# Prompt-side HGRN recurrence: head pipeline deepened from two stages to three, with state updates and output copies moved one step later

A Trainium2 kernel in raw Bass, reviewed for correctness before it was run.

## The reference

~~~python
import math
import jax, jax.numpy as jnp
from jax import lax
import numpy as np
D_MODEL = 1024
BATCH = 1
SEQ = 512
DEPTH = 2
DEC_BATCH = 8
DEC_SEQ = 1
PAST_LEN = 2048
PAGE_SIZE = 128
N_MIXERS = 2
NSA_HEADS = 16
NSA_KV_HEADS = 4
HEAD_DIM = 64
NSA_GROUP = NSA_HEADS // NSA_KV_HEADS
NSA_Q = NSA_HEADS * HEAD_DIM
NSA_KV = NSA_KV_HEADS * HEAD_DIM
NSA_IN = NSA_Q + 6 * NSA_KV + 3 * NSA_HEADS
BLOCK = 64
TOP_BLOCKS = 16
N_LOCAL_BLOCKS = 2
WINDOW = 512
QUERY_BLOCK = 16
FORCE_SCORE = 1e4
HGRN_HEADS = 8
HGRN_DK = D_MODEL // HGRN_HEADS
HGRN_DV = D_MODEL // HGRN_HEADS
HGRN_CHUNK = 64
N_BUCKETS = 32
MAX_DISTANCE = 1024
D_FF = ((8 * D_MODEL + 3 * 256 - 1) // (3 * 256)) * 256
N_NSA = (DEPTH + 1) // 2
N_HGRN = DEPTH // 2
kernel_name = "nsa_hgrn2_hybrid_step"
def rms_norm(x, w, eps=1e-6):
    xf = x.astype(jnp.float32)
    y = xf * lax.rsqrt(jnp.mean(xf * xf, axis=-1, keepdims=True) + eps)
    return (y * w.astype(jnp.float32)).astype(x.dtype)
def t5_bucket(dist):
    n = jnp.maximum(dist, 0)
    max_exact = N_BUCKETS // 2
    nf = jnp.maximum(n, 1).astype(jnp.float32)
    large = max_exact + (jnp.log(nf / max_exact) / math.log(MAX_DISTANCE / max_exact)
                         * (N_BUCKETS - max_exact)).astype(jnp.int32)
    large = jnp.minimum(large, N_BUCKETS - 1)
    return jnp.where(n < max_exact, n, large)
def masked_softmax(s, mask):
    s = jnp.where(mask, s.astype(jnp.float32), -jnp.inf)
    m = jnp.max(s, axis=-1, keepdims=True)
    m = jnp.where(jnp.isfinite(m), m, 0.0)
    e = jnp.exp(s - m)
    d = jnp.sum(e, axis=-1, keepdims=True)
    return e / jnp.where(d > 0, d, 1.0)
def compress_blocks(rows, pe, w1, w2):
    b, l, g, d = rows.shape
    z = rows.reshape(b, l // BLOCK, BLOCK, g, d) + pe[None, None, :, None, :]
    z = jnp.transpose(z, (0, 1, 3, 2, 4)).reshape(b, l // BLOCK, g, BLOCK * d)
    return jax.nn.silu(z @ w1) @ w2
def to_key_blocks(rows):
    b, l, g, d = rows.shape
    return jnp.transpose(rows.reshape(b, l // BLOCK, BLOCK, g, d), (0, 3, 1, 2, 4))
def nsa_split(h):
    b, t, _ = h.shape
    q = h[..., :NSA_Q].reshape(b, t, NSA_HEADS, HEAD_DIM)
    kv = h[..., NSA_Q:NSA_Q + 6 * NSA_KV].reshape(b, t, 3, 2, NSA_KV_HEADS, HEAD_DIM)
    gates = h[..., NSA_Q + 6 * NSA_KV:].reshape(b, t, 3, NSA_HEADS)
    return q, kv, gates
def nsa_attend(q, qpos, kc, vc, ks_blk, vs_blk, kw, vw, kwpos, gate_logits, rel_bias):
    b, t = q.shape[0], q.shape[1]
    G, R = NSA_KV_HEADS, NSA_GROUP
    scale = HEAD_DIM ** -0.5
    qg = q.reshape(b, t, G, R, HEAD_DIM)
    tab = rel_bias.reshape(N_BUCKETS, G, R)
    nb = kc.shape[1]
    blk = jnp.arange(nb)
    dist_c = qpos[:, None] - ((blk + 1) * BLOCK - 1)[None, :]
    bias_c = jnp.transpose(tab[t5_bucket(dist_c)], (2, 3, 0, 1))
    s_c = jnp.einsum('btgrd,bngd->bgrtn', qg, kc) * scale + bias_c
    p_c = masked_softmax(s_c, dist_c >= 0)
    o_c = jnp.einsum('bgrtn,bngd->btgrd', p_c, vc)
    imp = jnp.sum(p_c, axis=2)
    started = (blk * BLOCK)[None, :] <= qpos[:, None]
    cur = (qpos // BLOCK)[:, None]
    forced = started & ((blk[None, :] == 0) | (blk[None, :] > cur - N_LOCAL_BLOCKS))
    score = jnp.where(forced, FORCE_SCORE, jnp.where(dist_c >= 0, imp, -jnp.inf))
    top_val, top_idx = lax.top_k(score, min(TOP_BLOCKS, nb))
    gather = jax.vmap(jax.vmap(lambda kb, ib: kb[ib]))
    k_sel = gather(ks_blk, top_idx)
    v_sel = gather(vs_blk, top_idx)
    tok = top_idx[..., None] * BLOCK + jnp.arange(BLOCK)
    dist_s = qpos[None, None, :, None, None] - tok
    n_sel = top_idx.shape[-1] * BLOCK
    mask_s = ((top_val > -jnp.inf)[..., None] & (dist_s >= 0)).reshape(b, G, 1, t, n_sel)
    bias_s = tab[t5_bucket(dist_s), jnp.arange(G)[None, :, None, None, None]]
    bias_s = jnp.moveaxis(bias_s.reshape(b, G, t, n_sel, R), -1, 2)
    s_s = jnp.einsum('btgrd,bgtjd->bgrtj', qg, k_sel.reshape(b, G, t, n_sel, HEAD_DIM)) * scale + bias_s
    p_s = masked_softmax(s_s, mask_s)
    o_s = jnp.einsum('bgrtj,bgtjd->btgrd', p_s, v_sel.reshape(b, G, t, n_sel, HEAD_DIM))
    dist_w = qpos[:, None] - kwpos[None, :]
    mask_w = (dist_w >= 0) & (dist_w < WINDOW) & (kwpos[None, :] >= 0)
    bias_w = jnp.transpose(tab[t5_bucket(dist_w)], (2, 3, 0, 1))
    s_w = jnp.einsum('btgrd,bsgd->bgrts', qg, kw) * scale + bias_w
    p_w = masked_softmax(s_w, mask_w)
    o_w = jnp.einsum('bgrts,bsgd->btgrd', p_w, vw)
    gts = jax.nn.sigmoid(gate_logits.astype(jnp.float32)).reshape(b, t, 3, G, R, 1)
    o = gts[:, :, 0] * o_c + gts[:, :, 1] * o_s + gts[:, :, 2] * o_w
    return o.reshape(b, t, NSA_Q).astype(q.dtype)
def nsa_prompt(x, w_in, w_out, cmp_pe, cmp_w1, cmp_w2, rel_bias):
    b, s, _ = x.shape
    q, kv, gl = nsa_split(x @ w_in)
    kv_c, kv_s, kv_w = kv[:, :, 0], kv[:, :, 1], kv[:, :, 2]
    kc = compress_blocks(kv_c[:, :, 0], cmp_pe[0], cmp_w1[0], cmp_w2[0])
    vc = compress_blocks(kv_c[:, :, 1], cmp_pe[1], cmp_w1[1], cmp_w2[1])
    ks_blk = to_key_blocks(kv_s[:, :, 0])
    vs_blk = to_key_blocks(kv_s[:, :, 1])
    kw_pad = jnp.pad(kv_w, ((0, 0), (WINDOW, 0), (0, 0), (0, 0), (0, 0)))
    def query_block(i):
        q0 = i * QUERY_BLOCK
        qb = lax.dynamic_slice_in_dim(q, q0, QUERY_BLOCK, axis=1)
        gb = lax.dynamic_slice_in_dim(gl, q0, QUERY_BLOCK, axis=1)
        kwb = lax.dynamic_slice_in_dim(kw_pad, q0, WINDOW + QUERY_BLOCK, axis=1)
        qpos = q0 + jnp.arange(QUERY_BLOCK)
        kwpos = q0 - WINDOW + jnp.arange(WINDOW + QUERY_BLOCK)
        return nsa_attend(qb, qpos, kc, vc, ks_blk, vs_blk, kwb[:, :, 0], kwb[:, :, 1], kwpos, gb, rel_bias)
    o = lax.map(query_block, jnp.arange(s // QUERY_BLOCK))
    o = jnp.moveaxis(o, 0, 1).reshape(b, s, NSA_Q)
    win_buf = min(WINDOW, PAST_LEN)
    tail = kv_w[:, max(s - win_buf, 0):]
    if s < win_buf:
        tail = jnp.pad(tail, ((0, 0), (win_buf - s, 0), (0, 0), (0, 0), (0, 0)))
    return o @ w_out, kv_c, kv_s, tail
def nsa_sample(x, cache_cmp, cache_slc, win_state, page_table, w_in, w_out, cmp_pe, cmp_w1, cmp_w2, rel_bias):
    b, t, _ = x.shape
    q, kv, gl = nsa_split(x @ w_in)
    kv_c, kv_s, kv_w = kv[:, :, 0], kv[:, :, 1], kv[:, :, 2]
    pad = (-(PAST_LEN + t)) % BLOCK
    def full_rows(cache, new):
        past = cache[page_table].reshape(b, -1, *cache.shape[2:])
        rows = jnp.concatenate([past, new], axis=1)
        return jnp.pad(rows, ((0, 0), (0, pad), (0, 0), (0, 0), (0, 0)))
    fc = full_rows(cache_cmp, kv_c)
    fs = full_rows(cache_slc, kv_s)
    kc = compress_blocks(fc[:, :, 0], cmp_pe[0], cmp_w1[0], cmp_w2[0])
    vc = compress_blocks(fc[:, :, 1], cmp_pe[1], cmp_w1[1], cmp_w2[1])
    ks_blk = to_key_blocks(fs[:, :, 0])
    vs_blk = to_key_blocks(fs[:, :, 1])
    kw_all = jnp.concatenate([win_state, kv_w], axis=1)
    win_buf = win_state.shape[1]
    qpos = PAST_LEN + jnp.arange(t)
    kwpos = PAST_LEN - win_buf + jnp.arange(win_buf + t)
    o = nsa_attend(q, qpos, kc, vc, ks_blk, vs_blk, kw_all[:, :, 0], kw_all[:, :, 1], kwpos, gl, rel_bias)
    return o @ w_out, kv_c, kv_s, kw_all[:, t:]
def hgrn_chunk(S0, q, k, v, log_f):
    G = jnp.cumsum(log_f, axis=2)
    c = q.shape[2]
    causal = jnp.tril(jnp.ones((c, c), dtype=bool))
    diff = G[:, :, :, None, :] - G[:, :, None, :, :]
    decay = jnp.exp(jnp.where(causal[:, :, None], diff, -jnp.inf))
    attn = jnp.sum(q[:, :, :, None, :] * k[:, :, None, :, :] * decay, axis=-1)
    o = jnp.einsum('bhtk,bhkv->bhtv', q * jnp.exp(G), S0) + jnp.einsum('bhts,bhsv->bhtv', attn, v)
    G_last = G[:, :, -1, :]
    S = jnp.exp(G_last)[..., None] * S0 + jnp.einsum('bhsk,bhsv->bhkv', k * jnp.exp(G_last[:, :, None, :] - G), v)
    return o, S
def hgrn_recurrence(q, k, v, log_f, S0):
    b, h, t, _ = q.shape
    c = HGRN_CHUNK if t % HGRN_CHUNK == 0 else t
    n = t // c
    def split(a):
        return jnp.moveaxis(a.reshape(b, h, n, c, a.shape[-1]), 2, 0)
    def step(S, inp):
        o, S = hgrn_chunk(S, *inp)
        return S, o
    S_final, o = lax.scan(step, S0, (split(q), split(k), split(v), split(log_f)))
    return jnp.moveaxis(o, 0, 2).reshape(b, h, t, -1), S_final
def hgrn_mixer(x, S0, w_in, w_out, norm_w, lb):
    b, t, _ = x.shape
    hq, hf, hi, hg = jnp.split((x @ w_in).astype(jnp.float32), 4, axis=-1)
    def heads(a):
        return jnp.transpose(a.reshape(b, t, HGRN_HEADS, -1), (0, 2, 1, 3))
    f = lb + (1.0 - lb) * jax.nn.sigmoid(hf)
    o, S = hgrn_recurrence(heads(jax.nn.silu(hq)), heads(1.0 - f), heads(hi), heads(jnp.log(f)),
                           S0.astype(jnp.float32))
    o = rms_norm(jnp.transpose(o, (0, 2, 1, 3)), norm_w).reshape(b, t, D_MODEL)
    o = o * jax.nn.sigmoid(hg)
    return o.astype(x.dtype) @ w_out, S
def swiglu(x, w_gu, w_down):
    a, g = jnp.split(x @ w_gu, 2, axis=-1)
    return (jax.nn.silu(a) * g) @ w_down
def setup_inputs(seed: int = 0) -> dict:
    key = jax.random.key(seed)
    ks = jax.random.split(key, 24)
    n_pages = PAST_LEN // PAGE_SIZE
    n_used = DEC_BATCH * n_pages
    pool = n_used + (n_used + 3) // 4
    win_buf = min(WINDOW, PAST_LEN)
    nrm = jax.random.normal
    f32 = jnp.float32
    page_table = jax.random.permutation(ks[0], pool)[:n_used].reshape(DEC_BATCH, n_pages).astype(jnp.int32)
    return {
        "x_prompt": nrm(ks[1], (BATCH, SEQ, D_MODEL), f32),
        "x_sample": nrm(ks[2], (DEC_BATCH, DEC_SEQ, D_MODEL), f32),
        "cache_cmp_kv": nrm(ks[3], (N_NSA, pool, PAGE_SIZE, 2, NSA_KV_HEADS, HEAD_DIM), f32),
        "cache_slc_kv": nrm(ks[4], (N_NSA, pool, PAGE_SIZE, 2, NSA_KV_HEADS, HEAD_DIM), f32),
        "state_win_kv": nrm(ks[5], (N_NSA, DEC_BATCH, win_buf, 2, NSA_KV_HEADS, HEAD_DIM), f32),
        "state_hgrn": 0.5 * nrm(ks[6], (N_HGRN, DEC_BATCH, HGRN_HEADS, HGRN_DK, HGRN_DV), f32),
        "page_table": page_table,
        "norm_w": 1.0 + 0.05 * nrm(ks[7], (DEPTH, 4, D_MODEL), f32),
        "nsa_w_in": nrm(ks[8], (N_NSA, D_MODEL, NSA_IN), f32) * D_MODEL ** -0.5,
        "nsa_w_out": nrm(ks[9], (N_NSA, NSA_Q, D_MODEL), f32) * NSA_Q ** -0.5,
        "nsa_cmp_pe": 0.1 * nrm(ks[10], (N_NSA, 2, BLOCK, HEAD_DIM), f32),
        "nsa_cmp_w1": nrm(ks[11], (N_NSA, 2, BLOCK * HEAD_DIM, HEAD_DIM), f32) * (BLOCK * HEAD_DIM) ** -0.5,
        "nsa_cmp_w2": nrm(ks[12], (N_NSA, 2, HEAD_DIM, HEAD_DIM), f32) * HEAD_DIM ** -0.5,
        "rel_bias": 0.5 * nrm(ks[13], (N_BUCKETS, NSA_HEADS), f32),
        "hgrn_w_in": nrm(ks[14], (N_HGRN, D_MODEL, 4 * D_MODEL), f32) * D_MODEL ** -0.5,
        "hgrn_w_out": nrm(ks[15], (N_HGRN, D_MODEL, D_MODEL), f32) * D_MODEL ** -0.5,
        "hgrn_norm_w": 1.0 + 0.05 * nrm(ks[16], (N_HGRN, HGRN_DV), f32),
        "hgrn_lb_logits": nrm(ks[17], (DEPTH, HGRN_HEADS * HGRN_DK), f32),
        "ffn_w_gu": nrm(ks[18], (DEPTH, D_MODEL, 2 * D_FF), f32) * D_MODEL ** -0.5,
        "ffn_w_down": nrm(ks[19], (DEPTH, D_FF, D_MODEL), f32) * D_FF ** -0.5,
    }
def reference(x_prompt, x_sample, cache_cmp_kv, cache_slc_kv, state_win_kv, state_hgrn, page_table,
              norm_w, nsa_w_in, nsa_w_out, nsa_cmp_pe, nsa_cmp_w1, nsa_cmp_w2, rel_bias,
              hgrn_w_in, hgrn_w_out, hgrn_norm_w, hgrn_lb_logits, ffn_w_gu, ffn_w_down):
    lb_all = jnp.cumsum(jax.nn.softmax(hgrn_lb_logits.astype(jnp.float32), axis=0), axis=0)
    lb_all = lb_all - lb_all[0]
    hp, hs = x_prompt, x_sample
    p_cmp, p_slc, p_win, p_hgrn = [], [], [], []
    s_cmp, s_slc, s_win, s_hgrn = [], [], [], []
    for layer in range(DEPTH):
        j = layer // N_MIXERS
        nw = norm_w[layer]
        xp, xs = rms_norm(hp, nw[0]), rms_norm(hs, nw[0])
        if layer % N_MIXERS == 0:
            mp, c_p, sl_p, w_p = nsa_prompt(xp, nsa_w_in[j], nsa_w_out[j], nsa_cmp_pe[j], nsa_cmp_w1[j],
                                            nsa_cmp_w2[j], rel_bias)
            ms, c_s, sl_s, w_s = nsa_sample(xs, cache_cmp_kv[j], cache_slc_kv[j], state_win_kv[j], page_table,
                                            nsa_w_in[j], nsa_w_out[j], nsa_cmp_pe[j], nsa_cmp_w1[j],
                                            nsa_cmp_w2[j], rel_bias)
            p_cmp.append(c_p); p_slc.append(sl_p); p_win.append(w_p)
            s_cmp.append(c_s); s_slc.append(sl_s); s_win.append(w_s)
        else:
            S0 = jnp.zeros((hp.shape[0], HGRN_HEADS, HGRN_DK, HGRN_DV), jnp.float32)
            mp, S_p = hgrn_mixer(xp, S0, hgrn_w_in[j], hgrn_w_out[j], hgrn_norm_w[j], lb_all[layer])
            ms, S_s = hgrn_mixer(xs, state_hgrn[j], hgrn_w_in[j], hgrn_w_out[j], hgrn_norm_w[j], lb_all[layer])
            p_hgrn.append(S_p); s_hgrn.append(S_s)
        hp = hp + rms_norm(mp, nw[1])
        hs = hs + rms_norm(ms, nw[1])
        hp = hp + rms_norm(swiglu(rms_norm(hp, nw[2]), ffn_w_gu[layer], ffn_w_down[layer]), nw[3])
        hs = hs + rms_norm(swiglu(rms_norm(hs, nw[2]), ffn_w_gu[layer], ffn_w_down[layer]), nw[3])
    return (hp, hs, jnp.stack(p_cmp), jnp.stack(p_slc), jnp.stack(p_win), jnp.stack(p_hgrn),
            jnp.stack(s_cmp), jnp.stack(s_slc), jnp.stack(s_win), jnp.stack(s_hgrn))
_drawn_inputs = setup_inputs
def setup_inputs(seed=0):
    import zlib
    import numpy as np
    out = dict(_drawn_inputs(seed))
    spreads = {}
    factors = {}
    for name, (base, spread) in spreads.items():
        noise = np.random.default_rng([zlib.crc32(name.encode()), seed]).standard_normal(out[name].shape)
        drawn = base * np.exp(spread * noise) if base else spread * noise
        out[name] = __import__('jax').numpy.asarray(drawn.astype(out[name].dtype))
    for name, factor in factors.items():
        out[name] = (out[name] * factor).astype(out[name].dtype)
    return out
~~~

## The kernel before

This version passed the check below.

Parts that the change does not touch are left out, as marked.

~~~python
from contextlib import ExitStack
import numpy as np
import concourse.bass as bass
from concourse import mybir
F32 = mybir.dt.float32
F32R = mybir.dt.float32r
I32 = mybir.dt.int32
ALU = mybir.AluOpType
ACT = mybir.ActivationFunctionType
AX = mybir.AxisListType.X
P = 128
D_MODEL = 1024
KC = D_MODEL // P
SEQ = 512
NB = 8
T = SEQ + NB
TH = T // 2
TILES = SEQ // P
PAST = 2048
PAGES = PAST // P
POOL = 160
HEADS, KVH, HD = 16, 4, 64
GP = KVH // 2
REP = HEADS // KVH
BLOCK = 64
NBLK = PAST // BLOCK
PBLK = SEQ // BLOCK
WIN = 512
N_BUCKETS = 32
MAX_DISTANCE = 1024
D_FF = 2816
FF = D_FF // P
HH = 8
NSA_UNITS = 21
HGRN_UNITS = 32
EPS = 1e-6
NEG = -1e30
FLOOR = -1e20
Q_U, CK_U, CV_U, SK_U, SV_U, WK_U, WV_U, GATE_U = 0, 8, 10, 12, 14, 16, 18, 20
RING = 4
SUBK = 11
SKEW = SEQ + P
LEVELS = [64, 32, 16, 8, 4, 2]
class Seq:
# ... lines 45 to 50 left out
    def wait(self, n=None):
        self.eng.wait_ge(self.sem, self.base + (self.n if n is None else n))
    def link(self, ins):
        self(ins)
        self.wait()
class Core:
    def __init__(self, nc, ctx):
        self.nc = nc
        sb = lambda n, s, d=F32: ctx.enter_context(nc.sbuf_tensor(n, s, d))
        sem = lambda n: ctx.enter_context(nc.semaphore(n))
# ... lines 61 to 76 left out
def load_tile(eng, c, w, s, index, kcs):
    dst = c.ring[:, s, 0:kcs * P]
    src = w[bass.ds(index, 1)] if not isinstance(index, int) else w[index:index + 1]
    eng.dma_start(dst, src.rearrange("o p n -> p (o n)")).then_inc(c.loaded[s], 16)
def load_pages(eng, c, dst, src, first, count, loaded):
    def one(x):
        page = eng.value_load(c.pages[0:1, bass.ds(x + first, 1)], min_val=0, max_val=POOL - 1)
        eng.dma_start(dst[:, bass.ds(x, 1), :].rearrange("p o n -> p (o n)"),
                      src[bass.ds(page, 1)].rearrange("o p n -> p (o n)")).then_inc(loaded, 16)
    if count < 8:
        for x in range(count):
# ... lines 88 to 92 left out
def linear(c, name, w, n_units, subs, kcs, src, evac, nxt, scale=None, beside=None, norm=None):
# ... lines 94 to 99 left out
    with ExitStack() as ctx:
        ps = [ctx.enter_context(nc.psum_tensor(f"{name}_ps{j}", [P, 2, 512], F32)) for j in range(per)]
        wh = ctx.enter_context(nc.sbuf_tensor(f"{name}_w_hi", [P, 2, kcs * P], F32R))
        wl = ctx.enter_context(nc.sbuf_tensor(f"{name}_w_lo", [P, 2, kcs * P], F32R))
        if cut_here:
            xh, xl = [ctx.enter_context(nc.sbuf_tensor(f"{name}_x_{n}", [P, kcs, T], F32R)) for n in ("hi", "lo")]
            x_hi, x_lo = [nc.alloc_semaphore(f"{name}_x_{n}_cut") for n in ("hi", "lo")]
# ... lines 107 to 110 left out
        if norm is not None:
            summed, inverse, rooted, scaled, squared, added, own_done = [nc.alloc_semaphore(f"{name}_{n}") for n in
                ("token_sums", "inverse_means", "roots", "scaled", "squares", "squares_added", "chain")]
            x_new = [nc.alloc_semaphore(f"{name}_x_new{j}") for j in range(2)]
        block = ctx.enter_context(nc.Block())
        def rounds(eng, cut, first_done=None, tail=None):
            def step(i, s):
                if cut is not None:
                    cut(i, s)
# ... lines 120 to 164 left out
        def _(act):
            def cut(i, s):
                act.wait_ge(c.loaded[s], i * 16 + 16 * base_load[s])
                slot_free(act, i, s)
                act.activation(wh[:, s % 2, :], c.ring[:, s, 0:kcs * P], ACT.Copy).then_inc(c.hi_cut[s], 1)
            def cut_source():
                if post is not None:
                    root(1)
                for k in range(kcs):
                    if post is not None:
                        act.wait_ge(x_new[k % 2], k // 2 + 1)
                    act.activation(xh[:, k, :], src[:, k, :], ACT.Copy,
                                   scale=1.0 if scale is None else scale[:, k:k + 1]).then_inc(x_hi, 1)
                    if norm is not None:
                        if k >= 2:
# ... lines 180 to 186 left out
        def _(dve):
# ... lines 188 to 210 left out
            def update(k):
# ... lines 212 to 215 left out
                if k % 2 == 0:
                    dve.wait_ge(scaled, k + 1)
                    dve.tensor_tensor(src[:, k, :], src[:, k, :], y[:, 0, :], ALU.add).then_inc(x_new[0], 1)
                    dve.wait_ge(x_new[0], k // 2 + 1)
            def tail():
# ... lines 221 to 236 left out
        def _(pool):
            if post is not None:
                for k in range(1, kcs, 2):
                    pool.wait_ge(scaled, k + 1)
                    pool.tensor_tensor(src[:, k, :], src[:, k, :], y[:, 1, :], ALU.add).then_inc(x_new[1], 1)
                    pool.wait_ge(x_new[1], k // 2 + 1)
            rounds(pool, None)
# ... lines 244 to 284 left out
    for s in range(RING):
        c.done[s] += loops + (s < rest)
        c.loads[s] += loops - 1 + (s < rest) + (nxt is not None)
        if s < per:
            c.freed[s] += loops + (s < rest // subs)
def evac_scaled(c, dst, per=RING):
    def evac(eng, ps, j, i, ready):
        if eng is not c.nc.vector or j is None:
# ... lines 293 to 301 left out
def evac_swiglu(c, Hh, Hl, a_t, g_t, sems):
# ... lines 303 to 331 left out
    return evac
def evac_squares(c, dst, sq, ssq, sems, per):
    squared, added = sems
    base_free = list(c.freed)
    def evac(eng, ps, j, i, ready):
# ... lines 337 to 340 left out
        if eng is c.nc.scalar:
            ready(eng, j, i)
            out = pairs(dst[:, i * per + j, :]) if isinstance(i, int) else \
                dst[:, bass.ds(i * per + j, 1), :].rearrange("p o (h t) -> p (o h) t", h=2)
            eng.activation(out, ps[j][:, :, 0:TH], ACT.Copy).then_inc(c.psum_free[j], 1)
        if eng is c.nc.vector:
            eng.wait_ge(c.psum_free[j], i + (base_free[j] + 1))
# ... lines 348 to 351 left out
            eng.wait_ge(squared, i * per + (j + 1))
            eng.tensor_tensor(ssq[:, :], ssq[:, :], sq[:, :], ALU.add).then_inc(added, 1)
    return evac
def norm_step(c, name, ssq, post):
    pre = False
    nc = c.nc
    with ExitStack() as ctx:
        sem = lambda n: nc.alloc_semaphore(f"{name}_{n}")
# ... lines 360 to 362 left out
        ps = [ctx.enter_context(nc.psum_tensor(f"{name}_ps{j}", [P, 2, 512], F32)) for j in range(2)]
        sq = ctx.enter_context(nc.sbuf_tensor(f"{name}_squares", [P, 2, T], F32))
        y = ctx.enter_context(nc.sbuf_tensor(f"{name}_scaled", [P, 2, T], F32))
# ... lines 366 to 380 left out
        def _(act):
# ... lines 382 to 384 left out
            if pre:
                for k in range(KC):
# ... lines 387 to 390 left out
                    act.activation(sq[:, k % 2, :], c.X[:, k, :], ACT.Square).then_inc(squared, 1)
                act.wait_ge(mean_in, 2 if post is not None else 1)
                act.activation(c.rstd[:, :], c.rstd[:, :], ACT.Sqrt).then_inc(rooted, 1)
        @block.gpsimd
        def _(pool):
            if post is not None:
                for k in range(1, KC, 2):
                    pool.wait_ge(scaled, k + 1)
                    pool.tensor_tensor(c.X[:, k, :], c.X[:, k, :], y[:, 1, :], ALU.add).then_inc(x_new[1], 1)
                    pool.wait_ge(x_new[1], k // 2 + 1)
        @block.vector
        def _(dve):
# ... lines 403 to 406 left out
            if post is not None:
# ... lines 408 to 410 left out
                for k in range(KC):
# ... lines 412 to 415 left out
                    if k % 2 == 0:
                        dve.wait_ge(scaled, k + 1)
                        dve.tensor_tensor(c.X[:, k, :], c.X[:, k, :], y[:, 0, :], ALU.add).then_inc(x_new[0], 1)
                        dve.wait_ge(x_new[0], k // 2 + 1)
            if pre:
                dve.wait_ge(added, KC)
                inverse_mean(1)
PAGES_A_CHUNK = 32
def compress(c, HT, d, rows, first_in, kcT, kcBD, vcS, v_rep):
    nc = c.nc
    CH = PAGES_A_CHUNK
    NCH = NB * PAGES // CH
    with ExitStack() as ctx:
        sem = lambda n: nc.alloc_semaphore(f"cmp_{n}")
        sb = lambda n, s: ctx.enter_context(nc.sbuf_tensor(f"cmp_{n}", s, F32))
        w1 = sb("w1", [P, 2, BLOCK // 2, P])
        free = sb("small", [P, 1786])
        HN = NB * PAGES * 4 + 2 * PBLK
# ... lines 434 to 438 left out
        ps_c = [ctx.enter_context(nc.psum_tensor(f"cmp_ps{j}", [P, 512], F32)) for j in range(2)]
        ps_k = ctx.enter_context(nc.psum_tensor("cmp_psk", [P, 512], F32))
        ps_q = ctx.enter_context(nc.psum_tensor("cmp_psq", [P, 512], F32))
        ps_v = ctx.enter_context(nc.psum_tensor("cmp_psv", [P, 512], F32))
# ... lines 443 to 451 left out
        PR = GP * PBLK + 1
# ... lines 453 to 520 left out
        def _(act):
            for kv in range(2):
                act.wait_ge(chunk_done[0], kv * (NCH // 2) + 1)
                act.activation(pe_w[:, kv:kv + 1], ps_c[0][:, P + PR - 1:P + PR], ACT.Copy).then_inc(pe_out, 1)
                act.wait_ge(pe_out, kv + 1)
                act.activation(hid[:, kv, 512:528], ps_c[0][:, P:P + PR - 1], ACT.Silu, bias=pe_w[:, kv:kv + 1])\
# ... lines 527 to 560 left out
def attention_setup(c, HT, d, tabs, biasC, Vtok, gT, Vnew):
    nc = c.nc
    with ExitStack() as ctx:
        sem = lambda n: nc.alloc_semaphore(f"set_{n}")
        sb = lambda n, s: ctx.enter_context(nc.sbuf_tensor(f"set_{n}", s, F32))
        oh = sb("onehot", [N_BUCKETS + 1, 2, 1024])
        R = sb("bias_row", [16, 1024])
        sg = sb("gates", [48, T])
        ps = [ctx.enter_context(nc.psum_tensor(f"set_ps{j}", [P, 512], F32)) for j in range(6)]
# ... lines 570 to 616 left out
        def _(dve):
# ... lines 618 to 628 left out
            for i in range(TILES):
                dve.wait_ge(made, 6 + i)
                dve.tensor_copy(Vtok[:, i, :], (ps[5] if i % 2 == 0 else ps[0])[:, :]).then_inc(moved, 1)
def prompt_compressed(c, HT, d, kcBD, v_rep, T_bias, biasC, gT, Otok):
    nc = c.nc
    with ExitStack() as ctx:
        sem = lambda n: nc.alloc_semaphore(f"pc_{n}")
        sb = lambda n, s: ctx.enter_context(nc.sbuf_tensor(f"pc_{n}", s, F32))
        S = sb("scores", [P, TILES * HEADS, PBLK])
        mx = sb("max", [P, TILES * HEADS])
        sm = sb("sum", [P, TILES * HEADS])
        PT = sb("probsT", [P, SEQ])
# ... lines 641 to 643 left out
        ps_s = ctx.enter_context(nc.psum_tensor("pc_ps", [P, 512], F32))
        ps_t = ctx.enter_context(nc.psum_tensor("pc_pt", [P, 512], F32))
        ps_o = [ctx.enter_context(nc.psum_tensor(f"pc_po{j}", [P, 2, 512], F32)) for j in range(2)]
# ... lines 647 to 686 left out
        def _(dve):
# ... lines 688 to 709 left out
            for i in range(TILES):
                dve.wait_ge(outs, i + 1)
                dve.tensor_copy(Otok[:, i, :], ps_o[i % 2][:, :, :].rearrange("p a b -> p (a b)")).then_inc(outs_moved, 1)
def prompt_attention(c, HT, T_bias, Vtok, gT, Otok):
    nc = c.nc
    items = [(s, g2, br, i) for s in range(2) for g2 in range(2) for br in range(2) for i in range(TILES)]
    N = len(items)
    with ExitStack() as ctx:
        sem = lambda n: nc.alloc_semaphore(f"pa_{n}")
        sb = lambda n, s: ctx.enter_context(nc.sbuf_tensor(f"pa_{n}", s, F32))
# ... lines 720 to 722 left out
        E = [sb(f"exp{j}", [P, SEQ]) for j in range(3)]
        ET = [sb(f"expT{j}", [P, SEQ]) for j in range(2)]
# ... lines 725 to 728 left out
        ps_s = [ctx.enter_context(nc.psum_tensor(f"pa_s{j}", [P, 512], F32)) for j in range(2)]
        ps_t = [ctx.enter_context(nc.psum_tensor(f"pa_t{j}", [P, 512], F32)) for j in range(2)]
        ps_o = [ctx.enter_context(nc.psum_tensor(f"pa_o{j}", [P, 2, 512], F32)) for j in range(2)]
# ... lines 732 to 734 left out
        block = ctx.enter_context(nc.Block())
        waited = sem("waited")
        n_merge = 6
        @block.gpsimd
# ... lines 739 to 806 left out
        def _(dve):
            dve.sem_inc(merged, 1)
            dve.sem_inc(merged, 1)
            with dve.Fori(0, GP) as gp:
                with dve.Fori(0, 2) as rr:
# ... lines 812 to 835 left out
                    for n in range(N + 2):
                        if n < N:
# ... lines 838 to 842 left out
                            if n >= 3:
                                dve.wait_ge(expd, it * N + (n - 2))
                            dve.sem_inc(waited, 1)
                            dve.tensor_tensor_reduce(Sb[n % 3][:, 0:w], ps_s[n % 2][:, 0:w],
                                                     Tb[s][:, g2, SEQ - w:SEQ], -1.0, 3e38, ALU.add, ALU.min,
# ... lines 848 to 860 left out
def turn_outputs(c, Otok):
    nc = c.nc
    with ExitStack() as ctx:
        ps = [ctx.enter_context(nc.psum_tensor(f"to_ps{j}", [P, 512], F32)) for j in range(2)]
        turned = nc.alloc_semaphore("to_turned")
        moved = nc.alloc_semaphore("to_moved")
# ... lines 867 to 876 left out
        def _(dve):
            for u in range(KC):
                dve.wait_ge(turned, u + 1)
                dve.tensor_copy(c.XW[:, u, 0:SEQ], ps[u % 2][:, :]).then_inc(moved, 1)
def sample_scores(c, HT, d, tabs, kcT, psS, psW, psM, consts):
    nc = c.nc
    PG, SLOTS = 8, 4
    with ExitStack() as ctx:
        sem = lambda n: nc.alloc_semaphore(f"ss_{n}")
        sb = lambda n, s: ctx.enter_context(nc.sbuf_tensor(f"ss_{n}", s, F32))
# ... lines 887 to 968 left out
def sample_softmax(c, d, Ps, psS, psW, psM, consts):
# ... lines 970 to 972 left out
    with ExitStack() as ctx:
        sem = lambda n: nc.alloc_semaphore(f"sx_{n}")
        sb = lambda n, s: ctx.enter_context(nc.sbuf_tensor(f"sx_{n}", s, F32))
        ps_i = ctx.enter_context(nc.psum_tensor("sx_ps", [P, 512], F32))
# ... lines 977 to 1045 left out
def sample_values(c, d, Ps, vcS, Vnew):
    nc = c.nc
    Pslc, Pwin, Pcmp, _ = Ps
    PG, SLOTS = 8, 4
    turns = [Pslc[:, j * P:(j + 1) * P] for j in range(16)] + [Pwin[:, j * P:(j + 1) * P] for j in range(4)] + \
            [Pcmp[:, par, :] for par in range(2)]
    with ExitStack() as ctx:
        sem = lambda n: nc.alloc_semaphore(f"sv_{n}")
        sb = lambda n, s: ctx.enter_context(nc.sbuf_tensor(f"sv_{n}", s, F32))
        PT = sb("probsT", [P, len(turns), P])
# ... lines 1056 to 1059 left out
        ps_t = [ctx.enter_context(nc.psum_tensor(f"sv_t{j}", [P, 512], F32)) for j in range(2)]
        po = ctx.enter_context(nc.psum_tensor("sv_o", [HEADS, NB, 2 * P], F32))
        ps_back = ctx.enter_context(nc.psum_tensor("sv_back", [P, NB, GP, HEADS], F32))
        O = Pslc[0:HEADS, 0:NB * 2 * P].rearrange("p (b n) -> p b n", b=NB)
# ... lines 1064 to 1158 left out
def hgrn_gates(c, HT, d):
    nc = c.nc
    with ExitStack() as ctx:
        sem = lambda n: nc.alloc_semaphore(f"hg_{n}")
        sb = lambda n, s: ctx.enter_context(nc.sbuf_tensor(f"hg_{n}", s, F32))
# ... lines 1164 to 1181 left out
        def _(dve):
# ... lines 1183 to 1187 left out
            dve.wait_ge(expd, 1)
            own.link(dve.tensor_tensor(mx[:, :], lg[:, 0, :], lg[:, 1, :], ALU.add))
            own.link(dve.reciprocal(mx[:, :], mx[:, :]))
            own.link(dve.tensor_tensor(lg[:, :, :], lg[:, :, :], mx[:, :].unsqueeze(1).broadcast_to([P, 2, HH]), ALU.mult))
            own.link(dve.tensor_tensor(lb[:, :], lg[:, 0, :], lg[:, 1, :], ALU.add))
            own.link(dve.tensor_tensor(lb[:, :], lb[:, :], lg[:, 0, :], ALU.subtract))
            own.link(dve.tensor_scalar(om[:, :], lb[:, :], -1.0, 1.0, ALU.mult, ALU.add))
            dve.wait_ge(sig, 1)
            for h in range(HH):
                dve.tensor_scalar(HT[:, 8 + h, :], HT[:, 8 + h, :], om[:, h:h + 1], lb[:, h:h + 1], ALU.mult, ALU.add)\
                   .then_inc(f_done, 1)
def hgrn_prompt(c, HT, d):
    nc = c.nc
    fine = [16, 8, 4, 2, 1, 0]
    NL, NF = len(LEVELS), len(fine)
    COARSE = 3
    PICKS = {3: (0,), 4: (1,), 5: (2, 3), 6: (4, 5)}
    NE = NL + 2
    NM = 2 * NL + 1
    with ExitStack() as ctx:
        sem = lambda n: nc.alloc_semaphore(f"hp_{n}")
        sb = lambda n, s, t=F32: ctx.enter_context(nc.sbuf_tensor(f"hp_{n}", s, t))
        two = lambda n: [sb(f"{n}_{x}", [P, SEQ]) for x in range(2)]
        q, k, v, eG, ke, qe = [two(n) for n in ("q", "k", "v", "eG", "ke", "qe")]
        M = {m: two(f"m{m}") for m in LEVELS + [1]}
        lf, G, reset = [sb(n, [P, SEQ]) for n in ("log_f", "G", "reset")]
        Dl = [sb(f"diff{j}", [P, SEQ]) for j in range(2)]
        vt, kt = sb("v_tok", [P, SEQ]), sb("ke_tok", [P, SEQ])
        A = sb("A", [P, SEQ])
        masks = sb("masks", [P, NF, P], I32)
        S = [sb(f"S{j}", [P, P]) for j in range(2)]
        Sout = sb("S_out", [P, HH, P])
        ps_a = ctx.enter_context(nc.psum_tensor("hp_a", [P, 512], F32))
        ps_f = [ctx.enter_context(nc.psum_tensor(f"hp_f{j}", [P, 512], F32)) for j in range(2)]
        ps_t = [ctx.enter_context(nc.psum_tensor(f"hp_t{j}", [P, 512], F32)) for j in range(2)]
        ps_o = ctx.enter_context(nc.psum_tensor("hp_o", [P, 512], F32))
        ps_s = ctx.enter_context(nc.psum_tensor("hp_s", [P, 512], F32))
        const_in, cleared, staged, k_in, logs, scanned, diff, expd, mult, extra, turned, turned_out, coarse, \
            coarse_out, fine_done, fine_out, s_new, s_out, o_done, o_out, waited, saved = [sem(n) for n in
            ("const_in", "cleared", "staged", "keys", "logs", "scanned", "diffs", "exps", "products", "pool_products",
             "turned", "turned_out", "coarse", "coarse_out", "fine", "fine_out", "state_products", "states", "outputs",
             "outputs_out", "waited", "saved")]
        waited_pool = sem("pool_waited")
        block = ctx.enter_context(nc.Block())
        tiles = lambda a: a.rearrange("p (i t) -> p i t", i=TILES)
        of = lambda src, h: src[:, bass.ds(h, 1), 0:SEQ].rearrange("p o t -> p (o t)")
        def steps(eng, step):
            step(0, None, 0)
            with eng.Fori(0, HH // 2 - 1) as i:
                step(i * 2 + 1, i * 2, 1)
                step(i * 2 + 2, i * 2 + 1, 0)
            step(HH - 1, HH - 2, 1)
            step(None, HH - 1, 0)
        def has_next(h):
            return h is not None and not (isinstance(h, int) and h == HH - 1)
        def head_free(eng, h):
            if not (isinstance(h, int) and h == 0):
                eng.wait_ge(o_out, h)
        def factors_free(eng, h):
            if not (isinstance(h, int) and h == 0):
                eng.wait_ge(fine_done, (h - 1) * NF + 1)
        @block.sync
        def _(sp):
            sp.dma_start(masks[:, :, :], d["level_masks"]).then_inc(const_in, 16)
            sp.dma_start(reset[:, :], d["tile_reset"]).then_inc(const_in, 16)
            sp.wait_ge(s_out, 1 + HH * TILES)
            sp.dma_start(d["hgrn_p_out"], Sout[:, :, :]).then_inc(saved, 16)
            sp.wait_ge(saved, 16)
        def halves(a, m):
            b = a.rearrange("p (n two m) -> p n two m", two=2, m=m)
            return b[:, :, 0, :], b[:, :, 1, :]
        @block.gpsimd
        def _(pool):
            pool.memset(A[:, :], 0.0).then_inc(cleared, 1)
            pool.sem_inc(o_out, 1)
            def step(h, hb, p):
                if h is None:
                    return
                factors_free(pool, h)
                own = Seq(pool, staged, h * 2)
                pool.sem_inc(waited_pool, 1)
                own.link(pool.tensor_copy(q[p][:, :], of(HT, h)))
                pool.sem_inc(waited_pool, 1)
                own.link(pool.tensor_copy(v[p][:, :], of(HT, h + 16)))
                own = Seq(pool, extra, h * 3)
                m0, m1 = halves(M[1][p][:, :], 1)
                own.link(pool.tensor_tensor(m1, halves(q[p][:, :], 1)[1],
                                            HT[:, bass.ds(h + 8, 1), 1:SEQ:2].rearrange("p o t -> p (o t)").unsqueeze(2),
                                            ALU.mult))
                pool.wait_ge(k_in, h + 1)
                pool.sem_inc(waited_pool, 1)
                own.link(pool.tensor_copy(m0, halves(k[p][:, :], 1)[0]))
                pool.wait_ge(expd, h * NE + NE)
                head_free(pool, h)
                own.link(pool.tensor_tensor(qe[p][:, :], eG[p][:, :], q[p][:, :], ALU.mult))
            steps(pool, step)
        @block.vector
        def _(dve):
            dve.wait_ge(const_in, 32)
            dve.sem_inc(s_out, 1)
            def step(h, hb, p):
                if h is not None:
                    factors_free(dve, h)
                for n in range(NL + 1):
                    if h is not None:
                        if n < NL:
                            diffs(h, n + 1)
                        if n == 0:
                            dve.wait_ge(k_in, h + 1)
                            dve.wait_ge(staged, h * 2 + 1)
                        mults(h, p, n)
                    if hb is not None:
                        for x in PICKS.get(n, ()):
                            pick(hb, x)
                if has_next(h):
                    start(h + 1)
                if hb is not None:
                    states(hb, 1 - p)
            def start(h):
                dve.wait_ge(logs, h + 1)
                if not (isinstance(h, int) and h == 0):
                    dve.wait_ge(expd, h * NE)
                    dve.wait_ge(diff, h * NM)
                    dve.wait_ge(mult, h * NM)
                dve.tensor_tensor_scan(G[:, :], reset[:, :], lf[:, :], 0.0, ALU.mult, ALU.add).then_inc(scanned, 1)
                dve.wait_ge(scanned, h + 1)
                diffs(h, 0)
            def diffs(h, n):
# ... lines 1316 to 1318 left out
                if n < NL:
# ... lines 1320 to 1324 left out
                    dve.tensor_tensor(d1, g1, ref, ALU.subtract).then_inc(diff, 1)
                else:
                    end = tiles(G[:, :])[:, :, P - 1:P].broadcast_to([P, TILES, P])
                    dve.tensor_tensor(tiles(dl[:, :]), end, tiles(G[:, :]), ALU.subtract).then_inc(diff, 1)
            def mults(h, p, n):
                dl = Dl[n % 2]
                dve.wait_ge(expd, h * NE + (n + 1))
                if n < NL:
# ... lines 1333 to 1336 left out
                    dve.tensor_tensor(m1, d1, halves(q[p][:, :], m)[1], ALU.mult).then_inc(mult, 1)
                else:
                    dve.tensor_tensor(ke[p][:, :], dl[:, :], k[p][:, :], ALU.mult).then_inc(mult, 1)
            def pick(h, n):
                if n == 0:
                    dve.wait_ge(cleared, 1)
                    dve.wait_ge(coarse_out, h * 3 + 3)
                else:
                    dve.wait_ge(fine_out, h * NF + n)
                dve.wait_ge(fine_done, h * NF + (n + 2))
                dve.sem_inc(waited, 1)
                dve.copy_predicated(tiles(A[:, :]), masks[:, n, :].unsqueeze(1).broadcast_to([P, TILES, P]),
                                    tiles(ps_f[n % 2][:, :])).then_inc(fine_out, 1)
            def states(h, p):
                for i in range(TILES):
                    dve.wait_ge(s_new, h * TILES + (i + 1))
                    dst = S[(i + 1) % 2][:, :] if i < TILES - 1 else Sout[:, bass.ds(h, 1), :].rearrange("p o n -> p (o n)")
                    if i == 0:
                        dve.tensor_copy(dst, ps_s[:, 0:P]).then_inc(s_out, 1)
                    else:
                        dve.wait_ge(s_out, h * TILES + (i + 1))
                        dve.scalar_tensor_tensor(dst, S[i % 2][:, :], eG[p][:, (i + 1) * P - 1:(i + 1) * P],
                                                 ps_s[:, 0:P], ALU.mult, ALU.add).then_inc(s_out, 1)
            start(0)
            steps(dve, step)
        @block.scalar
        def _(act):
            def step(h, hb, p):
                if h is not None:
                    factors_free(act, h)
                    act.sem_inc(waited, 1)
                    act.activation(k[p][:, :], of(HT, h + 8), ACT.Copy, bias=1.0, scale=-1.0).then_inc(k_in, 1)
                for n in range(NL + 1):
                    if h is not None:
                        act.wait_ge(diff, h * NM + min(2 * (n + 1), NM))
                        act.activation(Dl[n % 2][:, :], Dl[n % 2][:, :], ACT.Exp).then_inc(expd, 1)
                    if n == COARSE and hb is not None:
                        coarse_levels(hb)
                if h is not None:
                    act.wait_ge(scanned, h + 1)
                    head_free(act, h)
                    if not (isinstance(h, int) and h == 0):
                        act.wait_ge(s_out, (h - 1) * TILES + 1)
                    act.activation(eG[p][:, :], G[:, :], ACT.Exp).then_inc(expd, 1)
                if has_next(h):
                    log(h + 1)
                if hb is not None:
                    act.wait_ge(turned, hb * 2 + 2)
                    act.activation(kt[:, :], ps_t[1][:, :], ACT.Copy).then_inc(turned_out, 1)
                    act.wait_ge(o_done, hb + 1)
                    act.sem_inc(waited, 1)
                    act.activation(of(c.XW, hb), ps_o[:, :], ACT.Copy).then_inc(o_out, 1)
            def log(h):
                if not (isinstance(h, int) and h == 0):
                    act.wait_ge(scanned, h)
                act.sem_inc(waited, 1)
                act.activation(lf[:, :], of(HT, h + 8), ACT.Ln).then_inc(logs, 1)
            def coarse_levels(hb):
                act.wait_ge(turned, hb * 2 + 1)
                act.activation(vt[:, :], ps_t[0][:, :], ACT.Copy).then_inc(turned_out, 1)
                act.wait_ge(coarse, hb + 1)
                act.wait_ge(cleared, 1)
                A4, a4 = tiles(A[:, :]), tiles(ps_a[:, :])
                for r0, r1, t0, t1 in ((0, 64, 64, 128), (0, 32, 32, 64), (64, 96, 96, 128)):
                    act.activation(A4[r0:r1, :, t0:t1], a4[r0:r1, :, t0:t1], ACT.Copy).then_inc(coarse_out, 1)
            log(0)
            steps(act, step)
        @block.tensor
        def _(pe):
            pe.sem_inc(fine_done, 1)
            def step(_, h, pa):
                if h is None:
                    return
                p = 1 - pa
                pe.wait_ge(staged, h * 2 + 2)
                for i in range(TILES):
                    mm = pe.transpose(ps_t[0][:, i * P:(i + 1) * P], v[p][:, i * P:(i + 1) * P], c.ident[:, :])
# ... lines 1414 to 1423 left out
                for n, m in enumerate(fine):
# ... lines 1425 to 1430 left out
                    if n >= 2:
                        pe.wait_ge(fine_out, h * NF + (n - 1))
                    a, b = (M[m][p], M[m][p]) if m else (k[p], q[p])
                    for i in range(TILES):
                        mm = pe.matmul(ps_f[n % 2][:, i * P:(i + 1) * P], a[:, i * P:(i + 1) * P],
# ... lines 1436 to 1445 left out
                pe.wait_ge(coarse_out, h * 3 + 3)
                pe.wait_ge(o_out, h + 1)
                for i in range(TILES):
                    t = slice(i * P, (i + 1) * P)
                    pe.wait_ge(s_out, h * TILES + (i + 1))
                    pe.matmul(ps_s[:, 0:P], kt[:, t], vt[:, t], start=True, stop=True).then_inc(s_new, 1)
                    mm = pe.matmul(ps_o[:, t], vt[:, t], A[:, t], start=True, stop=i == 0)
                    if i:
                        mm = pe.matmul(ps_o[:, t], S[i % 2][:, :], qe[p][:, t], start=False, stop=True)
                mm.then_inc(o_done, 1)
            steps(pe, step)
def hgrn_sample(c, HT, d):
    nc = c.nc
    with ExitStack() as ctx:
        sem = lambda n: nc.alloc_semaphore(f"hs_{n}")
        sb = lambda n, s: ctx.enter_context(nc.sbuf_tensor(f"hs_{n}", s, F32))
# ... lines 1462 to 1464 left out
        K = sb("keys", [P, HH, NB])
        ps_big = ctx.enter_context(nc.psum_tensor("hs_turned", [P, 2 * HH, P], F32))
        ps_k1 = ctx.enter_context(nc.psum_tensor("hs_outer", [P, NB, P], F32))
        ps_o = ctx.enter_context(nc.psum_tensor("hs_o", [P, HH, NB], F32))
# ... lines 1469 to 1516 left out
        def _(dve):
            dve.tensor_scalar(K[:, :, :], HT[:, 8:16, SEQ:T], -1.0, 1.0, ALU.mult, ALU.add).then_inc(keys, 1)
            dve.wait_ge(turned, 1)
            dve.tensor_copy(rows[:, :, :, :], ps_t).then_inc(rows_in, 1)
            for h in range(HH + 1):
# ... lines 1522 to 1525 left out
                if h:
                    dve.wait_ge(scaled, h)
                    dve.wait_ge(outer, h)
                    dve.tensor_tensor(S0[:, h - 1], S0[:, h - 1], ps_k[(h - 1) % 2], ALU.add).then_inc(stepped, 1)
            dve.wait_ge(mixed, 1)
            dve.tensor_copy(c.XW[:, :, SEQ:T], ps_o[:, :, :]).then_inc(picked, 1)
def hgrn_norm(c, HT, sq, onw):
    nc = c.nc
    with ExitStack() as ctx:
        sem = lambda n: nc.alloc_semaphore(f"hn_{n}")
        sb = lambda n, s: ctx.enter_context(nc.sbuf_tensor(f"hn_{n}", s, F32))
# ... lines 1537 to 1539 left out
        ps = ctx.enter_context(nc.psum_tensor("hn_ps", [HH, 2, 512], F32))
        ps_b = [ctx.enter_context(nc.psum_tensor(f"hn_spread{j}", [P, 2, 512], F32)) for j in range(2)]
# ... lines 1542 to 1561 left out
        def _(act):
            for h in range(HH):
                act.activation(sq[:, h, :], c.XW[:, h, :], ACT.Square).then_inc(squared, 1)
            act.wait_ge(mean_in, 1)
            act.activation(r[:, :], r[:, :], ACT.Sqrt).then_inc(rooted, 1)
# ... lines 1567 to 1585 left out
def program(nc, d):
    with ExitStack() as top:
        c = Core(nc, top)
        c.pages = top.enter_context(nc.sbuf_tensor("pages", [1, NB * PAGES], I32))
        onw = top.enter_context(nc.sbuf_tensor("hgrn_norm_w", [P, 1], F32))
        loaded = top.enter_context(nc.semaphore("setup_loaded"))
        with nc.Block() as block:
            @block.sync
            def _(sp):
                for dst, src in ((c.X[:, :, :], "x"), (c.nw[:, :, :, :], "norm_w"), (c.ident[:, :], "ident"),
                                 (c.pages[:, :], "page_table"), (onw[:, :], "hgrn_norm_w")):
                    sp.dma_start(dst, d[src]).then_inc(loaded, 16)
                for s in range(RING):
                    load_tile(sp, c, d["nsa_w_in"], s, s, KC)
# ... lines 1600 to 1606 left out
        def swiglu(layer, nxt, post):
            with ExitStack() as ctx:
                Hh, Hl = [ctx.enter_context(nc.sbuf_tensor(f"ffn{layer}_h_{n}", [P, FF, T], F32R)) for n in ("hi", "lo")]
                with ExitStack() as inner:
                    sb = lambda n, s: inner.enter_context(nc.sbuf_tensor(f"ffn{layer}_{n}", s, F32))
                    a_t, g_t = sb("a", [P, 2, T]), sb("g", [P, 2, T])
                    sems = ([nc.alloc_semaphore(f"ffn{layer}_silu{m}") for m in range(2)],
                            nc.alloc_semaphore(f"ffn{layer}_made"),
                            [nc.alloc_semaphore(f"ffn{layer}_used{m}") for m in range(2)])
# ... lines 1616 to 1619 left out
        def mixed(name, w, subs, kcs, src, nxt, Y, ssq):
            with nc.sbuf_tensor(f"{name}_sq", [P, T], F32) as sq:
                sems = [nc.alloc_semaphore(f"{name}_{n}") for n in ("squared", "added")]
                linear(c, name, w, KC, subs, kcs, src, evac_squares(c, Y, sq, ssq, sems, RING // subs), nxt)
        with ExitStack() as nsa:
            nsa.enter_context(nc.cleanup_on_exit())
            sb = lambda n, s: nsa.enter_context(nc.sbuf_tensor(n, s, F32))
            HT = sb("HT", [P, NSA_UNITS, T])
# ... lines 1628 to 1631 left out
            with ExitStack() as cm:
                rows = cm.enter_context(nc.sbuf_tensor("cmp_rows", [P, 2 * PAGES_A_CHUNK * 256 + (GP * PBLK + 1) * BLOCK], F32))
                first_in = nc.alloc_semaphore("cmp_first_rows_loaded")
                def first_chunks(sp, step):
                    flat = rows[:, 0:2 * PAGES_A_CHUNK * 256].rearrange("p (g n) -> p g n", n=256)
                    for x in range(4):
# ... lines 1638 to 1649 left out
            with ExitStack() as pr:
                sp_ = lambda n, s: pr.enter_context(nc.sbuf_tensor(n, s, F32))
# ... lines 1652 to 1655 left out
                with ExitStack() as bc:
                    biasC = bc.enter_context(nc.sbuf_tensor("biasC", [P, TILES, HEADS, PBLK], F32))
# ... lines 1658 to 1661 left out
            with ExitStack() as sa:
                ss = lambda n, s: sa.enter_context(nc.sbuf_tensor(n, s, F32))
                Ps = (ss("Pslc", [P, PAST + 1]), ss("Pwin", [P, WIN]), ss("Pcmp", [P, 2, P]), None)
                bmask, gsum = ss("bmask", [P, NB]), ss("gsum", [P, P])
                with ExitStack() as pp:
                    psS = pp.enter_context(nc.psum_tensor("psS", [P, 4, 512], F32))
                    psW = pp.enter_context(nc.psum_tensor("psW", [P, 512], F32))
                    psM = pp.enter_context(nc.psum_tensor("psM", [P, 512], F32))
# ... lines 1670 to 1672 left out
            with nc.sbuf_tensor("nsa_out_ssq", [P, T], F32) as squares:
                mixed("nsa_out", d["nsa_w_out"], 1, KC, c.XW, (d["w_gu0"], KC), c.XW, squares)
                norm_step(c, "nsa_out_norm", squares, (c.XW, c.nw[:, 0, 1]))
        c.XW = top.enter_context(nc.sbuf_tensor("mixer_out", [P, KC, T], F32))
        ssq = top.enter_context(nc.sbuf_tensor("squares_summed", [P, T], F32))
        with nc.cleanup_on_exit():
            swiglu(0, (d["hgrn_w_in"], KC), None)
        with ExitStack() as hg:
            hg.enter_context(nc.cleanup_on_exit())
            sb = lambda n, s: hg.enter_context(nc.sbuf_tensor(n, s, F32))
            HT = sb("HT2", [P, HGRN_UNITS, T])
            with nc.sbuf_tensor("hgrn_in_y", [P, 2, T], F32) as y, nc.sbuf_tensor("hgrn_in_sq", [P, 2, T], F32) as sq:
# ... lines 1685 to 1689 left out
            with nc.sbuf_tensor("hgrn_squares", [P, HH, T], F32) as squares:
# ... lines 1691 to 1695 left out
        out_done = top.enter_context(nc.semaphore("y_out"))
# ... lines 1697 to 1712 left out
def unit_tiles(w, subs, kcs):
    K, N = w.shape
# ... lines 1715 to 1737 left out
def kernel(x_prompt, x_sample, cache_cmp_kv, cache_slc_kv, state_win_kv, state_hgrn, page_table, norm_w, nsa_w_in,
# ... lines 1739 to 1742 left out
    A = lambda a: np.asarray(a)
    C = np.ascontiguousarray
# ... lines 1745 to 1789 left out
    d = {n: nc.dram_tensor(f"in_{n}", v.shape, mybir.dt.from_np(v.dtype), kind="ExternalInput").ap()
# ... lines 1791 to 1793 left out
    for n, s in outs.items():
        d[n] = nc.dram_tensor(f"out_{n}", s, F32, kind="ExternalOutput").ap()
    d["gate_scratch"] = nc.dram_tensor("gate_scratch", (48, NB), F32, kind="Internal").ap()
    d["bias_skew"] = nc.dram_tensor("bias_skew", (P, HEADS, SKEW), F32, kind="Internal").ap()
    d["bias_scratch"] = nc.dram_tensor("bias_scratch", (16, 1024), F32, kind="Internal").ap()
# ... lines 1799 to 1810 left out
~~~

## The change

The change stops the vector and scalar engines from ending each step waiting on the tensor engine's state and output products. Each step now carries three heads: `h` builds decay factors, `hb` assembles the attention matrix `A`, and `hc` runs its state chain and output copy. The four state updates are interleaved with the first factor levels. The output copy moves to the middle of the next step, and the picks move later to give the tensor engine more slack.

~~~diff
--- before.py
+++ after.py
@@ -1200,9 +1200,9 @@
     nc = c.nc
     fine = [16, 8, 4, 2, 1, 0]
     NL, NF = len(LEVELS), len(fine)
     COARSE = 3
-    PICKS = {3: (0,), 4: (1,), 5: (2, 3), 6: (4, 5)}
+    PICKS = {4: (0,), 5: (1,), 6: (2, 3, 4, 5)}
     NE = NL + 2
     NM = 2 * NL + 1
     with ExitStack() as ctx:
         sem = lambda n: nc.alloc_semaphore(f"hp_{n}")
@@ -1231,14 +1231,15 @@
         block = ctx.enter_context(nc.Block())
         tiles = lambda a: a.rearrange("p (i t) -> p i t", i=TILES)
         of = lambda src, h: src[:, bass.ds(h, 1), 0:SEQ].rearrange("p o t -> p (o t)")
         def steps(eng, step):
-            step(0, None, 0)
+            step(0, None, None, 0)
+            step(1, 0, None, 1)
             with eng.Fori(0, HH // 2 - 1) as i:
-                step(i * 2 + 1, i * 2, 1)
-                step(i * 2 + 2, i * 2 + 1, 0)
-            step(HH - 1, HH - 2, 1)
-            step(None, HH - 1, 0)
+                step(i * 2 + 2, i * 2 + 1, i * 2, 0)
+                step(i * 2 + 3, i * 2 + 2, i * 2 + 1, 1)
+            step(None, HH - 1, HH - 2, 0)
+            step(None, None, HH - 1, 1)
         def has_next(h):
             return h is not None and not (isinstance(h, int) and h == HH - 1)
         def head_free(eng, h):
             if not (isinstance(h, int) and h == 0):
@@ -1259,9 +1260,9 @@
         @block.gpsimd
         def _(pool):
             pool.memset(A[:, :], 0.0).then_inc(cleared, 1)
             pool.sem_inc(o_out, 1)
-            def step(h, hb, p):
+            def step(h, hb, hc, p):
                 if h is None:
                     return
                 factors_free(pool, h)
                 own = Seq(pool, staged, h * 2)
@@ -1284,9 +1285,9 @@
         @block.vector
         def _(dve):
             dve.wait_ge(const_in, 32)
             dve.sem_inc(s_out, 1)
-            def step(h, hb, p):
+            def step(h, hb, hc, p):
                 if h is not None:
                     factors_free(dve, h)
                 for n in range(NL + 1):
                     if h is not None:
@@ -1295,15 +1296,15 @@
                         if n == 0:
                             dve.wait_ge(k_in, h + 1)
                             dve.wait_ge(staged, h * 2 + 1)
                         mults(h, p, n)
+                    if hc is not None and n < TILES:
+                        state(hc, p, n)
                     if hb is not None:
                         for x in PICKS.get(n, ()):
                             pick(hb, x)
                 if has_next(h):
                     start(h + 1)
-                if hb is not None:
-                    states(hb, 1 - p)
             def start(h):
                 dve.wait_ge(logs, h + 1)
                 if not (isinstance(h, int) and h == 0):
                     dve.wait_ge(expd, h * NE)
@@ -1346,33 +1347,35 @@
                 dve.wait_ge(fine_done, h * NF + (n + 2))
                 dve.sem_inc(waited, 1)
                 dve.copy_predicated(tiles(A[:, :]), masks[:, n, :].unsqueeze(1).broadcast_to([P, TILES, P]),
                                     tiles(ps_f[n % 2][:, :])).then_inc(fine_out, 1)
-            def states(h, p):
-                for i in range(TILES):
-                    dve.wait_ge(s_new, h * TILES + (i + 1))
-                    dst = S[(i + 1) % 2][:, :] if i < TILES - 1 else Sout[:, bass.ds(h, 1), :].rearrange("p o n -> p (o n)")
-                    if i == 0:
-                        dve.tensor_copy(dst, ps_s[:, 0:P]).then_inc(s_out, 1)
-                    else:
-                        dve.wait_ge(s_out, h * TILES + (i + 1))
-                        dve.scalar_tensor_tensor(dst, S[i % 2][:, :], eG[p][:, (i + 1) * P - 1:(i + 1) * P],
-                                                 ps_s[:, 0:P], ALU.mult, ALU.add).then_inc(s_out, 1)
+            def state(h, p, i):
+                dve.wait_ge(s_new, h * TILES + (i + 1))
+                dst = S[(i + 1) % 2][:, :] if i < TILES - 1 else Sout[:, bass.ds(h, 1), :].rearrange("p o n -> p (o n)")
+                if i == 0:
+                    dve.tensor_copy(dst, ps_s[:, 0:P]).then_inc(s_out, 1)
+                else:
+                    dve.wait_ge(s_out, h * TILES + (i + 1))
+                    dve.scalar_tensor_tensor(dst, S[i % 2][:, :], eG[p][:, (i + 1) * P - 1:(i + 1) * P],
+                                             ps_s[:, 0:P], ALU.mult, ALU.add).then_inc(s_out, 1)
             start(0)
             steps(dve, step)
         @block.scalar
         def _(act):
-            def step(h, hb, p):
+            def step(h, hb, hc, p):
                 if h is not None:
                     factors_free(act, h)
                     act.sem_inc(waited, 1)
                     act.activation(k[p][:, :], of(HT, h + 8), ACT.Copy, bias=1.0, scale=-1.0).then_inc(k_in, 1)
                 for n in range(NL + 1):
                     if h is not None:
                         act.wait_ge(diff, h * NM + min(2 * (n + 1), NM))
                         act.activation(Dl[n % 2][:, :], Dl[n % 2][:, :], ACT.Exp).then_inc(expd, 1)
-                    if n == COARSE and hb is not None:
-                        coarse_levels(hb)
+                    if n == COARSE:
+                        if hc is not None:
+                            outputs(hc)
+                        if hb is not None:
+                            coarse_levels(hb)
                 if h is not None:
                     act.wait_ge(scanned, h + 1)
                     head_free(act, h)
                     if not (isinstance(h, int) and h == 0):
@@ -1382,11 +1385,12 @@
                     log(h + 1)
                 if hb is not None:
                     act.wait_ge(turned, hb * 2 + 2)
                     act.activation(kt[:, :], ps_t[1][:, :], ACT.Copy).then_inc(turned_out, 1)
-                    act.wait_ge(o_done, hb + 1)
-                    act.sem_inc(waited, 1)
-                    act.activation(of(c.XW, hb), ps_o[:, :], ACT.Copy).then_inc(o_out, 1)
+            def outputs(h):
+                act.wait_ge(o_done, h + 1)
+                act.sem_inc(waited, 1)
+                act.activation(of(c.XW, h), ps_o[:, :], ACT.Copy).then_inc(o_out, 1)
             def log(h):
                 if not (isinstance(h, int) and h == 0):
                     act.wait_ge(scanned, h)
                 act.sem_inc(waited, 1)
@@ -1403,9 +1407,9 @@
             steps(act, step)
         @block.tensor
         def _(pe):
             pe.sem_inc(fine_done, 1)
-            def step(_, h, pa):
+            def step(_, h, hc, pa):
                 if h is None:
                     return
                 p = 1 - pa
                 pe.wait_ge(staged, h * 2 + 2)
~~~

## The check

The check is the build for the chip, then a run in the instruction-level simulator with its race detector on. The run must end, and the outputs must be finite and agree with the reference within bounds. The ways it can end:

A. it passes
B. a data race: two accesses to the same memory (SBUF, PSUM or DRAM) that nothing orders, a PSUM bank conflict among them
C. a semaphore race: a wait that different increments can meet, or an increment or clear that is not ordered with a wait and can change what the wait sees
D. deadlock or hang: instructions wait on each other for ever, whether the build finds the cycle, the simulator stops, or the run times out
E. NaN or inf turns up in an output or on the way
F. wrong values: finite, but they differ from the reference by more than the check allows
G. a read of memory that was never written or still holds another tile's data, or an access out of bounds
H. the build refuses the kernel: no space, an operand or instruction that the hardware rules do not allow, or a check of the builder such as low-precision accumulation
I. the chip stops the program with an error

## The review, before the run

**Schedule.** With `HH = 8`, the peeled steps take h = 0 and 1. The three trips take h = 2..7, hb = 1..6 and hc = 0..5. The tail takes (None, 7, 6) and (None, None, 7). Each head passes each stage once. The tensor engine's `p = 1 - pa` matches hb's parity, and `state(hc, p, n)` is right because hc = h-2 shares h's parity.

**`eG[p]`.** `state` reads it for hc, and the scalar engine rewrites it for h in the same step. The write follows `head_free` (`o_out >= h`, so outputs through h-2) and `act.wait_ge(s_out, (h - 1) * TILES + 1)`. With the initial increment, that second wait covers every state through h-2. Safe.

**`A`, `vt`, `kt`.** The scalar engine runs `outputs(hc)`, which waits for `o_done`, before `coarse_levels(hb)`. All tensor reads for the previous head are therefore finished before the rewrite. Pick 0 waits for `coarse_out`. Safe.

**`ke`, `qe`, `q`, `k`, `v`, `M`.** `factors_free` covers the fine products of h-2. `ke[p]` is rewritten at n = 6, after the states of hc have waited for `s_new`. `qe[p]` is guarded by `head_free`. Safe.

**`S`, `ps_s`, `ps_o`.** The `s_new`/`s_out` chain is unchanged, and `ps_o` waits for `o_out >= h + 1`. The seven 2 KiB PSUM tensors fill one bank each. Safe.

**Deadlock.** `outputs(hc)` at n = 3 needs states 0 to 2, which the vector engine issues at n = 0 to 2. Those need exponentials 0 to 2 of the same step, which come earlier on the scalar engine. The kt copy, all six picks and the coarse copies of hc belong to the previous step. No cycle found.

**Counts.** `s_out` ends at 33, which meets the final store's wait. `PICKS` still covers 0..5 once, in order. Each `fine_out` and `fine_done` threshold is reachable.

**Least trusted: `has_next` against the new loop.** It returns `h is not None and not (isinstance(h, int) and h == HH - 1)`, so it recognises the last head only as a Python integer.

The old schedule peeled `step(HH - 1, HH - 2, 1)`, so h = 7 was an integer. Now head 7 is `i * 2 + 3` on trip i = 2. That is a loop expression, so `has_next` is true and the body emits `log(h + 1)` and `start(h + 1)` for head 8, which does not exist.

- `log(8)` waits for `scanned >= 8`, which is met, then runs `act.activation(lf[:, :], of(HT, h + 8), ACT.Ln)` on unit 16.
- Unit 16 is inside the 32 units of `HT2`, so no bounds check stops it.
- Units 8..15 hold the forget gates. Unit 16 is head 0's value row, which the pool engine copies with `of(HT, h + 16)`. It is a raw linear projection with values of both signs.
- About half of its logarithms are NaN.
- `start(8)` then finds `logs` at 9, `expd` at 64, and `diff` and `mult` at 104. All are met, so nothing hangs. It scans the NaNs into `G`, and `diffs(8, 0)` puts them in `Dl[0]`.

No later step reads `lf`, `G` or `Dl`, because both tail steps have h = None. The outputs should stay finite and correct. The failure therefore depends on the simulator rejecting a non-finite intermediate result. The kernel's finite sentinels (`NEG = -1e30` and the `3e38` clamp) suggest that intermediates are held to that. The earlier trips show no race that would be reported first.

The repair is to peel the last head so that it is an integer again.

Chances: A 11%, B 4%, C 2%, D 3%, E 74%, F 2%, G 2%, H 1%, I 1%.

Forecast: E

## The result

The version produced NaN or inf.

~~~text
NonfiniteError: dt.float32@HT2_set:R[Activation_tmp_14169][[16640, 128], [1, 512]]_acted has 31967 nan elements, 48.77777099609375%
~~~

## The repair

A later version passed the same check. Against the failing version:

~~~diff
--- before.py
+++ after.py
@@ -1228,21 +1228,23 @@
              "turned", "turned_out", "coarse", "coarse_out", "fine", "fine_out", "state_products", "states", "outputs",
              "outputs_out", "waited", "saved")]
         waited_pool = sem("pool_waited")
         block = ctx.enter_context(nc.Block())
         tiles = lambda a: a.rearrange("p (i t) -> p i t", i=TILES)
         of = lambda src, h: src[:, bass.ds(h, 1), 0:SEQ].rearrange("p o t -> p (o t)")
         def steps(eng, step):
             step(0, None, None, 0)
             step(1, 0, None, 1)
-            with eng.Fori(0, HH // 2 - 1) as i:
+            with eng.Fori(0, HH // 2 - 2) as i:
                 step(i * 2 + 2, i * 2 + 1, i * 2, 0)
                 step(i * 2 + 3, i * 2 + 2, i * 2 + 1, 1)
+            step(HH - 2, HH - 3, HH - 4, 0)
+            step(HH - 1, HH - 2, HH - 3, 1)
             step(None, HH - 1, HH - 2, 0)
             step(None, None, HH - 1, 1)
         def has_next(h):
             return h is not None and not (isinstance(h, int) and h == HH - 1)
         def head_free(eng, h):
             if not (isinstance(h, int) and h == 0):
                 eng.wait_ge(o_out, h)
         def factors_free(eng, h):
             if not (isinstance(h, int) and h == 0):
~~~

## Why

**The fault.** `has_next` decides whether a step prepares another head:

`return h is not None and not (isinstance(h, int) and h == HH - 1)`

It recognises the last head only when `h` is a Python integer. The old `steps` met that need by peeling `step(HH - 1, HH - 2, 1)`. Inside its loop the largest head was 6, whose successor is 7.

The new `steps` peels heads 0 and 1 at the front and leaves the rest to `with eng.Fori(0, HH // 2 - 1) as i:`. That is 3 trips, and `step(i * 2 + 3, i * 2 + 2, i * 2 + 1, 1)` takes h = 3, 5 and 7. Head 7 is now a loop expression, so `isinstance(h, int)` is false and `has_next` is true. The body is emitted once for all trips, so on the third trip it also runs `log(h + 1)` with head 8, although heads end at 7.

**How the message arises.** `log` issues `act.activation(lf[:, :], of(HT, h + 8), ACT.Ln)`. For head 8 this reads unit 16.

`HT2` is `[P, HGRN_UNITS, T]` with 32 units, so unit 16 is in bounds. Units 8 to 15 hold the forget gates, which are positive. Unit 16 is head 0's value row, read by the pool engine as `of(HT, h + 16)`. In the reference it is the raw projection `hi`, which takes both signs, and the logarithm of a negative number is NaN.

The message fits in three ways:
- The partition step 16640 is 32 × 520, one row of `HT2`.
- The pattern `[1, 512]` is one `SEQ` row at a register-held offset, which is what `of` builds from a loop value.
- 31967 of 128 × 512 = 65536 elements is 48.78 %, about half, as signed data would give.

Two scalar activations in this function read `HT` through `of`: the Copy into `k` and the Ln. Only the Ln turns finite input into NaN.

**The repair.** `Fori(0, HH // 2 - 2)` makes 2 trips, covering heads 2 to 5. The line `step(HH - 1, HH - 2, HH - 3, 1)` makes head 7 an integer again, so `has_next` is false and neither `log(8)` nor `start(8)` is emitted.

The line `step(HH - 2, HH - 3, HH - 4, 0)` only carries head 6, which the shorter loop no longer reaches, because a trip covers two heads to keep the buffer parity. `has_next(6)` is true and prepares head 7, as it should.

This is a cure: the computation for the missing head is gone. Nothing else in the function changed. The moved `PICKS`, `state` and `outputs` remain in the version that passed, so they did not cause the failure.

**What is not settled.** The message does not name the unit; unit 16 follows from counting the trips. The run stopped at the Ln, so `start(8)` with its scan and differences was not run. Whether the outputs of the failing version would have matched the reference was not run either.

## On a chip

By the code, the outputs would probably be unharmed: the results of the extra logarithm go to `lf`, then `G` and `Dl[0]`, and the two tail steps with h = None read none of these, so the cost would be one needless logarithm, one scan and one level of differences. This rests on the code alone and was not run on a chip.

## The review in hindsight

The review named the cause and chose the right letter. The deciding step was to put the new loop beside `has_next` and ask what type head 7 has: "Now head 7 is `i * 2 + 3` on trip i = 2." It then followed `log(8)` to unit 16, noted that the bounds allow it, and predicted that "About half of its logarithms are NaN"; the run counted 48.78 %.

It also argued that the semaphore waits for head 8 are all met, so there would be no hang; the run stopped too early to test that for `start(8)`. It argued too that no output would read the result, so the forecast depended on the simulator rejecting a non-finite intermediate result. It inferred that from the kernel's finite sentinels and marked it as the open point; the run confirmed it. The repair it proposed, peeling the last head so that it is an integer, is the one that passed.

## What to carry to other kernels

When a change alters which iterations are peeled from a hardware loop, recheck every helper that tests `isinstance(h, int)` or compares with a first or last index. An `isinstance(h, int)` test is true only in steps emitted with a Python integer; the loop expression `i * 2 + 3` here fails it on every trip. Count the largest index the body reaches on its last trip and follow each `h + 1` prefetch from it. An overrun that stays in bounds and is never used can still fail a check that rejects NaN in intermediate results.
